# A change to a kernel

A Trainium2 kernel in raw Bass. Each change is traced through the code before it is run; then its result is given, and at the end why.

## The inputs

From the reference program:

~~~python
D_MODEL = 1024
BATCH = 1
SEQ = 512
DEPTH = 2
DEC_BATCH = 8
DEC_SEQ = 1
PAST_LEN = 2048
PAGE_SIZE = 128
D_SSM = D_MODEL // 2
SSM_GROUP = 16
N_GROUPS = D_SSM // SSM_GROUP
SSM_N = 64
N_HEADS = 8
HEAD_DIM = 64
D_ATT = N_HEADS * HEAD_DIM
IDX_HEADS = 8
IDX_DIM = 64
INDEX_TOPK = 256
Q_BLOCK = 32
IDX_SCALE = IDX_DIM ** -0.5 * IDX_HEADS ** -0.5
ATT_SCALE = HEAD_DIM ** -0.5
D_FF = 2816
EPS = 1e-6
IN_WIDTHS = (D_SSM, D_ATT, D_ATT, D_ATT, IDX_HEADS * IDX_DIM, IDX_DIM, IDX_HEADS, D_MODEL, D_MODEL)
IN_WIDTH = sum(IN_WIDTHS)
kernel_name = "hybrid_s5_dsa_macaron_decode_step"
_gather_rows = jax.vmap(lambda rows, ids: rows[ids])
~~~

The reference program's inputs, by name, type and shape:

~~~text
x_prompt: float32 [1, 512, 1024]
x_sample: float32 [8, 1, 1024]
cache_k: float32 [2, 160, 128, 8, 64]
cache_v: float32 [2, 160, 128, 8, 64]
cache_idx_k: float32 [2, 160, 128, 64]
state_ssm_re: float32 [2, 8, 32, 64]
state_ssm_im: float32 [2, 8, 32, 64]
page_table: int32 [8, 16]
c_prompt: float32 [1, 1024]
c_sample: float32 [8, 1024]
mod_w: float32 [2, 1024, 9216]
mod_b: float32 [2, 9216]
norm_pre: float32 [2, 3, 1024]
norm_post: float32 [2, 3, 1024]
ffn1_in: float32 [2, 1024, 5632]
ffn1_out: float32 [2, 2816, 1024]
w_in: float32 [2, 1024, 4680]
ssm_log_dt: float32 [2, 32]
ssm_a_re: float32 [2, 32, 64]
ssm_a_im: float32 [2, 32, 64]
ssm_b_re: float32 [2, 32, 64, 16]
ssm_b_im: float32 [2, 32, 64, 16]
ssm_c_re: float32 [2, 32, 16, 64]
ssm_c_im: float32 [2, 32, 16, 64]
ssm_d: float32 [2, 512]
glu_w: float32 [2, 512, 1024]
glu_v: float32 [2, 512, 1024]
w_branch_attn: float32 [2, 512, 1024]
w_out: float32 [2, 1024, 1024]
ffn2_in: float32 [2, 1024, 5632]
ffn2_out: float32 [2, 2816, 1024]
~~~

## The kernel

This version passes the check below. Parts that the changes do not touch are left out, as marked.

~~~python
import concourse.bass as bass
import concourse.mybir as mybir
import numpy as np
FP32 = mybir.dt.float32
FP32R = mybir.dt.float32r
BF16 = mybir.dt.bfloat16
I32 = mybir.dt.int32
ALU = mybir.AluOpType
ACT = mybir.ActivationFunctionType
AX = mybir.AxisListType
P = 128
EPS = 1e-6
BIG = 1e30
CAUSAL_FILL = -3.0e38
# ... lines 15 to 17 left out
        self.eng, self.sem, self.n, self.off = eng, sem, 0, None
# ... lines 19 to 24 left out
    def step(self, ins):
        self(ins)
        self.wait()
    def rolled(self, trips, per, body, first=0):
        n0 = self.n
        if trips - first > 1:
            with self.eng.Fori(first, trips - 1) as i:
                self.off = (i - first) * per if first else i * per
                body(i)
                assert self.n == n0 + per, (self.n - n0, per)
            self.off = None
            self.n = n0 + (trips - 1 - first) * per
        n1 = self.n
        body(trips - 1)
        assert self.n == n1 + per, (self.n - n1, per)
class Chunk:
    def __init__(self, base, shift, elems, in_place=False):
        self.slot, self.shift, self.elems, self.base, self.in_place = base % 4, shift, elems, base, in_place
    def number(self, plus=0):
        return self.base + plus if self.shift is None else self.shift + (self.base + plus)
# ... lines 45 to 47 left out
def build(nc, io, dims):
    (L, T, DEC, DM, DFF, DSSM, GC, NG, NS, H, HD, IH, IDX, PAST, PAGE, NPHYS, TOPK_P, TOPK_S) = dims
    KD = DM // P
    TOK = T + DEC
    HALF = TOK // 2
    TT = T // P
# ... lines 54 to 58 left out
    DA = H * HD
    HPAD = TOK
# ... lines 61 to 64 left out
    LC = 4
    BLK = 8 * P
# ... lines 67 to 72 left out
    phases, evicts_a, evicts_d = {}, {}, {}
    c = a = d = 0
    for name, chunks, elems, ea, ed in (
            ('mod', 4 * MOD_FIRST, BLK, MOD_FIRST, MOD_FIRST),
            ('f1i0', 4 * FH[0], BLK, FH[0], FH[0]), ('f1o0', 16, FH[0] // 2 * P, 8, 0),
# ... lines 78 to 90 stand in the diff
        return phases['qi'][0] <= base < phases['f2i0'][0]
    def chunk(name, j, i=0, stride=0):
        base = phases[name][0] + j
        if type(i) is int:
            base += i * stride
            return Chunk(base, None, sizes[base], in_place(base)) if base < CHUNKS else None
        return Chunk(base, i * stride, sizes[base], in_place(base))
    def sb(name, shape, dt=FP32):
        return nc.alloc_sbuf_tensor(name, shape, dt)
    x_at = (nc.sbuf_base + 31) // 32 * 32
    if x_at > nc.sbuf_base:
        nc.alloc_sbuf_tensor("align", [P, x_at - nc.sbuf_base], mybir.dt.uint8)
    xT = sb("xT", [P, KD, TOK])
    h_at = (nc.sbuf_base + 31) // 32 * 32
    h_hi = nc.alloc_sbuf_tensor("h_hi", [P, KD, HPAD], FP32R)
    l_at = (nc.sbuf_base + 31) // 32 * 32
    h_lo = nc.alloc_sbuf_tensor("h_lo", [P, KD, HPAD], FP32R)
# ... lines 108 to 113 left out
    ones = sb("ones", [P, P])
    sel18 = sb("sel18", [2 * NC, NC])
    samesample = sb("samesample", [P, P])
    before = sb("before", [P, P])
    pick_at = (nc.sbuf_base + 31) // 32 * 32
    pick = sb("pick", [DEC, DEC, P])
    spread = sb("spread", [DEC, P])
# ... lines 121 to 145 left out
    tmpn = nr("tmpn", [P, 2, TOK])
    hf = nr("hf", [P, 2, TOK])
    sq = nr("sq", [P, 2, TOK])
# ... lines 149 to 154 stand in the diff
    v_s = mr("v_s", [KIW, DA])
    qs_at = mr.at
    q_s = mr("q_s", [DEC, DA])
# ... lines 158 to 168 left out
    def over(name, shape, at, dt=FP32):
        return nc.alloc_sbuf_tensor_at(name, shape, dt, offset=at)
# ... lines 171 to 174 left out
    w_hi = over("w_hi", [P, 4, BLK], ring0 + 4 * BLK * 4, FP32R)
# ... lines 176 to 179 left out
    def lows(ch):
        return lo_over if ch.in_place else lo_apart
# ... lines 182 to 195 left out
    gT = mix("gT", [P, 2 * KD, TOK])
# ... lines 197 to 199 left out
    y_hi = over("y_hi", [P, KD // 2, TOK], u_at, FP32R)
# ... lines 201 to 203 left out
    y_lo = mix("y_lo", [P, KD // 2, TOK], FP32R)
# ... lines 205 to 229 left out
    qs = sq_("qs", [P, 2, DEC, IH])
    wdg = sq_("wdg", [DEC, DEC, IH])
# ... lines 232 to 235 left out
    mix.at = kk_at + LC * 2 * GC * 4 * 2
    knb = sk_("knb", [NS, P])
# ... lines 238 to 246 left out
    S = mix("S", [P, PAGE + 1])
# ... lines 248 to 272 left out
    cg = tail("cg", [P, 4])
    gi = tail("gi", [P, 2 * DEC], I32)
    vb = tail("vb", [P, 2, 2 * DEC])
    nsel8 = tail("nsel8", [P, DEC])
    assert tail.at <= ca_at
    tail.at = ca_at
# ... lines 279 to 282 left out
    eq = tail("eq", [P, PAGE + 1])
    gt = over("gt", [P, PAGE + 1], fin_at)
    sl = over("sl", [P, PAGE + 1], counting_at)
# ... lines 286 to 288 left out
    mx_hi = mx("mx_hi", [P, KD, TOK], FP32R)
    mx_lo = mx("mx_lo", [P, KD, TOK], FP32R)
    ar = Region(x_at, x_at + KD * TOK * 4)
    bias_at = ar.at
    bias = ar("bias", [P, TT, T])
    score_at = ar.at
# ... lines 295 to 301 left out
    ex = over("ex", [P, 2, T], lg_at + 2 * T * 4)
    K_BUFS = 3
# ... lines 304 to 310 stand in the diff
    ay = Region(qi_at, ylo_at)
    Lg = ay("Lg", [P, DEC, 2, H])
# ... lines 313 to 315 left out
    of_sample = ay("of_sample", [DEC * H, DEC])
    dg64 = ay("dg64", [DEC * H, DEC * H])
# ... lines 318 to 323 stand in the diff
    PS = nc.alloc_psum_tensor("PS", [P, 4, 2, 512])
    sems = {}
    def sem(name):
        if name not in sems:
            sems[name] = nc.alloc_semaphore(name)
        return sems[name]
# ... lines 330 to 412 left out
    hi_done, lo_done, chunk_used = sem("hi_done"), sem("lo_done"), sem("chunk_used")
    ev_a, ev_d = sem("ev_a"), sem("ev_d")
    act_own, dve_own = sem("act_own"), sem("dve_own")
    vec_in, vec_turned, vec_ready = sem("vec_in"), sem("vec_turned"), sem("vec_ready")
# ... lines 417 to 424 stand in the diff
                            'w_branch_attn', 'w_out')}
    kout_sent = [sem(f"kout_sent{q}") for q in range(2)]
# ... lines 427 to 455 stand in the diff
    w_turned, nk_used = sem("w_turned"), sem("nk_used")
    mod_added, exd_zeroed, heads_masked, att_s_done = (sem(n) for n in ("mod_added", "exd_zeroed", "heads_masked", "att_s_done"))
# ... lines 458 to 466 left out
    def trips(eng, n, body):
        with eng.Fori(0, n - 1) as i:
            body(i)
        body(n - 1)
    def layer(l):
        lds = bass.ds(l, 1)
        def rows_of(name, k0, nk, col, width):
            return W[name][lds, k0 * P if type(k0) is int else 0:(k0 + nk) * P if type(k0) is int else nk * P,
                           bass.ds(col, width)].rearrange("a (k p) n -> p (a k) n", p=P)
# ... lines 476 to 478 left out
        with nc.Block() as block:
            @block.sync
            def _(sp):
                def load(ch, parts):
                    if in_place(ch.base - 4 if ch.shift is None else ch.base):
                        sp.wait_ge(chunk_used, ch.number(-3))
                    elif ch.shift is not None or ch.base >= 4:
                        sp.wait_ge(lo_done, ch.number(-3))
                    dst = stage[:, ch.slot, 0:ch.elems]
                    sp.dma_start(dst.rearrange("p (k n) -> p k n", k=parts.shape[1]), parts)\
                        .then_inc(stage_full[ch.slot], 16)
# ... lines 490 to 544 left out
                with sp.Fori(0, 2) as i:
# ... lines 546 to 551 stand in the diff
                flat = "a b g n -> (a b g n)"
                out('ssm_re_prompt', finT[0:GP, :], lambda v: v.rearrange(flat).rearrange("(c p) -> c p", p=P), states_sent)
                out('ssm_im_prompt', finT[GP:2 * GP, :], lambda v: v.rearrange(flat).rearrange("(c p) -> c p", p=P), states_sent)
                sp.wait_ge(states_out, 2)
# ... lines 556 to 566 left out
                sp.wait_ge(rows_out, 1)
# ... lines 568 to 586 stand in the diff
            @block.scalar
            def _(act):
                own = Chain(act, act_own)
                def split(ch):
                    if ch is None:
                        return
                    act.wait_ge(stage_full[ch.slot], ch.arrivals())
                    if ch.shift is not None or ch.base >= 4:
                        act.wait_ge(chunk_used, ch.number(-3))
                    nc.scalar.activation(w_hi[:, ch.slot, 0:ch.elems], stage[:, ch.slot, 0:ch.elems], ACT.Copy)\
                        .then_inc(hi_done, 1)
                def std(n):
                    act.wait_ge(sumT_ready, n + 1)
                    own(nc.scalar.activation(stdT[:, 0:TT], PS[:, 3, 1, 16:16 + TT], ACT.Sqrt, bias=eps[:], scale=1.0 / DM))
                    nc.scalar.activation(stdT[0:DEC, TT:TT + 1], PS[0:DEC, 3, 1, 16 + TT:17 + TT], ACT.Sqrt,
                                         bias=eps[0:DEC, :], scale=1.0 / DM).then_inc(std_ready, 1)
# ... lines 603 to 607 left out
                def modulate(j):
                    for k in range(KD):
                        n = j * KD + k
                        act.wait_ge(xn_ready, n + 1)
# ... lines 612 to 619 stand in the diff
# ... lines 620 to 697 left out
                def copy_pair(dst, u, func=ACT.Copy, sem_=ev_a):
                    nc.scalar.activation(dst, PS[:, u, :, 0:HALF], func).then_inc(sem_, 1)
# ... lines 700 to 709 stand in the diff
                    act.wait_ge(c_turned2, 2)
                    for r, scale in enumerate((1.0, -1.0)):
                        nc.scalar.activation(C0[:, r].rearrange("p a b -> p (a b)"), PS[:, 2, r, :], ACT.Copy, scale=scale)\
                            .then_inc(ct_ready, 1)
# ... lines 714 to 720 stand in the diff
                        outputs_turned()
                    act.wait_ge(chunk_used, chunk('qi', u).number(1))
# ... lines 723 to 790 left out
                for u in range(8):
                    split(chunk('qk', u + 2))
                    act.wait_ge(chunk_used, chunk('qk', u).number(1))
                    copy_pair(halves((qT if u < 4 else kT)[:, u % 4:u % 4 + 1, :]), (u + 1) % 2)
# ... lines 795 to 802 stand in the diff
                    nc.scalar.activation(vP[:, t, :], PS[:, 1 + t // 2, t % 2, :], ACT.Copy).then_inc(ev_a, 1)
                nc.scalar.activation(v_s[0:DEC, :], PS[64:KIW, 3, 0, :], ACT.Copy).then_inc(ev_a, 1)
# ... lines 805 to 834 left out
                def exps(n):
# ... lines 836 to 839 left out
                    nc.scalar.activation(ex[:, n % 2, 0:nk], lg[:, n % 2, 0:nk], ACT.Exp, bias=att1[:, 1, n:n + 1],
                                         accum_out=att1[:, 2, n:n + 1]).then_inc(ex_ready, 1)
# ... lines 842 to 847 left out
                def attended(t):
# ... lines 849 to 882 stand in the diff
# ... lines 883 to 896 left out
            def _(pe):
                def mm(out, lhsT, rhs, start=True, stop=True):
                    return nc.tensor.matmul(out, lhsT, rhs, start=start, stop=stop)
# ... lines 900 to 935 left out
                def tile(pair, chunks, rhs, first=0, h_waits=None, between={}, before_rest=None):
                    x_hi, x_lo = rhs
                    total = sum(n for _, _, n, _ in chunks)
                    for ch, k0, n, M in chunks:
                        if k0 and before_rest is not None:
                            before_rest()
                        pe.wait_ge(lo_done, ch.number(1))
                        for k in range(n):
                            if h_waits is not None:
                                pe.wait_ge(h_lo_ready, h_waits + k0 + k + 1)
                            for w, x in ((w_hi, x_hi), (w_hi, x_lo), (lows(ch), x_hi)):
                                for half in range(2):
                                    last = mm(PS[0:M, pair, half, 0:HALF], w[:, ch.slot, k * M:(k + 1) * M],
                                              x[:, first + k0 + k, half * HALF:(half + 1) * HALF],
                                              start=(k0 + k == 0 and w is w_hi and x is x_hi),
                                              stop=(k0 + k == total - 1 and w is not w_hi))
                            if k == n - 1:
                                last.then_inc(chunk_used, 1)
                            if k in between:
                                between[k]()
                def evicted(phase):
                    pe.wait_ge(ev_a, evicts_a[phase])
                    if evicts_d[phase]:
                        pe.wait_ge(ev_d, evicts_d[phase])
# ... lines 960 to 1022 left out
                def parameters_turned():
# ... lines 1024 to 1036 stand in the diff
                            last = turn(PS[:, 2, r, t * P:(t + 1) * P], cx[:, r, t, :], P)
# ... lines 1038 to 1041 left out
                for u in range(4):
                    if u == 0:
# ... lines 1044 to 1050 stand in the diff
                         between={3: outputs_turned} if u == 1 else {})
# ... lines 1052 to 1069 left out
                def new_weights():
                    pe.wait_ge(ev_a, evicts_a['ki'] + 1)
# ... lines 1072 to 1079 stand in the diff
                    pe.wait_ge(pages_in, l * 16 + 16)
# ... lines 1081 to 1182 left out
                for j in range(4):
                    ch = chunk('v', j)
                    pe.wait_ge(lo_done, ch.number(1))
                    for t in range(TT + 1):
                        cols = slice(t * P, (t + 1) * P) if t < TT else slice(TOK - KIW, TOK)
                        out = PS[0:KIW, 3, 0, :] if t == TT else PS[:, 1 + t // 2, t % 2, :]
                        for k in range(2):
                            for w, x in ((w_hi, h_hi), (w_hi, h_lo), (lows(ch), h_hi)):
                                last = mm(out, x[:, 2 * j + k, cols], w[:, ch.slot, k * DA:(k + 1) * DA],
# ... lines 1192 to 1198 stand in the diff
                    last.then_inc(turned, 1)
# ... lines 1200 to 1204 left out
                    last = turn(PS[:, 3, 0, t * KIW:(t + 1) * KIW], kiT[0:KIW, t * P:(t + 1) * P], KIW)
# ... lines 1206 to 1217 stand in the diff
                    for s in range(PAGE // 4):
                        slot = q * (PAGE // 4) + s
# ... lines 1220 to 1251 left out
                def values(n):
# ... lines 1253 to 1256 left out
                    for b in range(t + 1):
# ... lines 1258 to 1270 stand in the diff
                    if n + 2 < len(units_):
                        logits(n + 2)
# ... lines 1273 to 1282 stand in the diff
                turn(PS[0:DEC * H, 1, 1, 0:P], b64[:, 0, :], P).then_inc(mx_turned, 1)
# ... lines 1284 to 1297 left out
                for f in range(4):
# ... lines 1299 to 1311 stand in the diff
                    for u in range(4):
                        pe.wait_ge(ev_a, i * 4 + (evicts_a['wo'] + u - 3))
                        tile(u, [(chunk('wo', u, i, 4), 0, KD, P)], (mx_hi, mx_lo))
# ... lines 1315 to 1320 left out
            def _(dve):
                own = Chain(dve, dve_own)
                def split(ch):
                    if ch is None:
                        return
                    dve.wait_ge(hi_done, ch.number(1))
                    nc.vector.tensor_tensor(lows(ch)[:, ch.slot, 0:ch.elems], stage[:, ch.slot, 0:ch.elems],
                                            w_hi[:, ch.slot, 0:ch.elems].bitcast(FP32), ALU.subtract).then_inc(lo_done, 1)
# ... lines 1329 to 1468 left out
                def V(i):
                    return sm[:, i, :]
# ... lines 1471 to 1479 left out
                def samples_operands():
# ... lines 1481 to 1490 left out
                    own(nc.vector.tensor_copy(knb[:].rearrange("p (b g) -> p b g", g=NPG),
                                              kiT[0:IDX, T:TOK].unsqueeze(2).to_broadcast([IDX, DEC, NPG])))
# ... lines 1493 to 1501 stand in the diff
                    ts(new2[:, 1:2], lastpage[:], -1.0, 3.0e38, ALU.add, ALU.mult)
# ... lines 1503 to 1536 left out
                def outputs_blocked():
                    dve.wait_ge(ssm_in, SSM_IN)
                    for r in range(2):
                        for q in range(2):
                            i = nc.vector.tensor_scalar(cx[:, r, :, q * NS:(q + 1) * NS], craw[:, r], parity[:, q:q + 1], None, ALU.mult)
                            if q == 0:
# ... lines 1543 to 1553 stand in the diff
                    ts(smi[:], V(4), float(1 / (2 * np.pi)), None, ALU.mult)
# ... lines 1555 to 1561 stand in the diff
                    ts(V(11), V(11), -2.0, 1.0, ALU.mult, ALU.add)
# ... lines 1563 to 1770 left out
                for u in range(8):
# ... lines 1772 to 1777 left out
# ... lines 1778 to 1784 stand in the diff
                own(nc.vector.tensor_copy(q_s[:], PS[0:DEC, 2, 1, :]))
# ... lines 1786 to 1791 left out
                for q in kout_sent:
# ... lines 1793 to 1812 stand in the diff
# ... lines 1813 to 1847 left out
                own.step(nc.vector.reduce_sum(nl[:], prn[:].rearrange("p (h d) -> p h d", d=HD), AX.X))
# ... lines 1849 to 1856 stand in the diff
# ... lines 1857 to 1873 left out
                def attended(t):
# ... lines 1875 to 1890 stand in the diff
                own(nc.vector.reduce_sum(of_sample[:], square.rearrange("p (b h) -> p b h", h=H), AX.X))
# ... lines 1892 to 1923 left out
                nc.vector.tensor_tensor(own_head[:].rearrange("p (h d) -> p h d", d=HD),
                                        PS[0:DEC * H, 0, 0, :].rearrange("p (h d) -> p h d", d=HD),
                                        of_head[:].unsqueeze(2).to_broadcast([DEC * H, H, HD]), ALU.mult).then_inc(heads_masked, 1)
# ... lines 1927 to 1959 stand in the diff
                        split(chunk('wo', u + 2, i, 4))
# ... lines 1961 to 2120 left out
def program(nc, shapes):
    io = {n: nc.dram_tensor(f"in_{n}", s, dt, kind="ExternalInput").ap() for n, (s, dt) in shapes.items()}
    B, T, DM = shapes['x_prompt'][0]
    DEC = shapes['x_sample'][0][0]
    L, NPHYS, PAGE, H, HD = shapes['cache_k'][0]
    IDX = shapes['cache_idx_k'][0][3]
    NG, NS = shapes['state_ssm_re'][0][2:]
    GC = shapes['ssm_b_re'][0][3]
# ... lines 2129 to 2131 left out
    IH = 8
# ... lines 2133 to 2152 left out
~~~

## The check

Each version is built for the chip and then run in the instruction-level simulator with its race detector on. The run must end, and the outputs must be finite and agree with the reference within bounds. A version can fail by a data race, a semaphore race, a deadlock, NaN or inf, wrong values, a read of memory that it has not written, or a refusal by the build. The simulator fills memory that was never written with NaN and refuses most reads of bytes that still belong to an earlier tile. The race detector takes semaphore waits and drains, with what follows from them, as order. Queue order serves between TensorE's matmuls and transposes, except in the row-tile case below; on another engine it does not order a compute instruction's write after an earlier compute instruction's read, whatever the distance. It also counts as data races, when nothing orders them, two engines on one PSUM bank and 32-partition quadrant, reads included; two matmuls from different row tiles of one tiling mode into one bank and quadrant; and two Pool instructions in which different Q7 cores both read or both write the same 16 partitions, the cores being counted from each operand's start partition. A wait on an engine's compute instruction covers its earlier compute instructions. Most reads of SBUF or PSUM bytes last written under another tensor's name are refused, padding included.

## Change 1, to the kernel above

~~~diff
--- before.py
+++ after.py
@@ -78,13 +78,14 @@
             ('f1i1', 4 * FH[1], BLK, FH[1], FH[1]), ('f1o1', 16, FH[1] // 2 * P, 0, 8),
             ('qi', 4, BLK, 4, 0), ('ki', 1, KD * KIW, 1, 0), ('u', 4, BLK, 4, 0), ('gates', 16, BLK, 16, 0),
             ('qk', 8, BLK, 8, 0), ('v', 4, BLK, 5, 0),
-            ('glu', 24, 4 * P, 8, 16), ('wo', 8, BLK, 8, 0),
+            ('glu', 16, 4 * P, 0, 0), ('br', 8, 4 * P, 0, 8), ('wo', 8, BLK, 8, 0),
             ('f2i0', 2 * FH[0], BLK, FH[0], FH[0]), ('f2o0', 16, FH[0] // 2 * P, 8, 0),
             ('f2i1', 2 * FH[1], BLK, FH[1], FH[1]), ('f2o1', 16, FH[1] // 2 * P, 0, 8)):
         phases[name] = (c, chunks, elems)
         evicts_a[name], evicts_d[name] = a, d
         c, a, d = c + chunks, a + ea, d + ed
     CHUNKS = c
+    q_hold = nc.dram_tensor("q_hold", (DEC, DA), FP32, kind="Internal").ap()
     x_hold = nc.dram_tensor("x_hold", (P, KD * TOK), FP32, kind="Internal").ap()
     sizes = [e for (_, n, e) in phases.values() for _ in range(n)]
     def in_place(base):
@@ -149,6 +150,7 @@
     ssum = nr("ssum", [P, TOK])
     diag = nr("diag", [P, TT, P])
     mr = Region(arena0, norm_end)
+    ki_at = mr.at
     kiT = mr("kiT", [P, TOK])
     kiD = mr("kiD", [P, TOK])
     vs_at = mr.at
@@ -304,7 +306,8 @@
     ROWS = 2 * DA * 4
     kv = [over(f"kv{i}", [P, 2, DA], at) for i, at in enumerate((
         kv0_at, l_at, l_at + ROWS, bias_at, bias_at + ROWS, lg_at, lg_at + ROWS, rv_at))]
-    prk = over("prk", [P, 2, DA], score_at)
+    prk = over("prk", [P, 2, DA], ki_at)
+    qb = over("qb", [P, 4, DA], score_at)
     Exd = over("Exd", [P, (2 * DEC + 2) * DEC * H], score_at)
     own_head = over("own_head", [DEC * H, DA], kout_at)
     prn = over("prn", [DEC, DA], kout_at)
@@ -318,6 +321,7 @@
     m64 = ay("m64", [DEC * H, 1])
     nl = ay("nl", [DEC, H])
     dgr = ay("dgr", [P, 2, P])
+    sg = ay("sg", [P, 2, HALF])
     nld = ay("nld", [DEC, DEC, H])
     pnd = ay("pnd", [DEC, DEC, H])
     sample_beside = {6 + 3 * b: b for b in range(DEC)}
@@ -417,8 +421,8 @@
     rows_copied, rows_turned = sem("rows_copied"), sem("rows_turned")
     sq_ready, sq_added, sumT_ready = sem("sq_ready"), sem("sq_added"), sem("sumT_ready")
     std_ready, diag_ready, rstd_ready = sem("std_ready"), sem("diag_ready"), sem("rstd_ready")
-    xn_ready, hf_ready, h_hi_ready, h_lo_ready, hs_ready = (sem(n) for n in (
-        "xn_ready", "hf_ready", "h_hi_ready", "h_lo_ready", "hs_ready"))
+    xn_ready, h_hi_ready, h_lo_ready, hs_ready = (sem(n) for n in (
+        "xn_ready", "h_hi_ready", "h_lo_ready", "hs_ready"))
     x_ready = sem("x_ready")
     hid_hi_ready, hid_lo_ready = sem("hid_hi_ready"), sem("hid_lo_ready")
     W = {n: io[n] for n in ('mod_w', 'ffn1_in', 'ffn1_out', 'ffn2_in', 'ffn2_out', 'w_in', 'glu_w', 'glu_v',
@@ -427,29 +431,31 @@
     (out_done, kout_ready, rows_out, turned, ssm_in, states_out, att_s_ready) = (
         sem(n) for n in ("out_done", "kout_ready", "rows_out", "turned", "ssm_in", "states_out",
                          "att_s_ready"))
-    (dt_ready, mag_asked, mag_ready, sin_asked, sin_ready, par_turned, h0_turned, h0_ready, cx_ready, bx_ready, c_turned2,
-     b_turned, bt_ready, ct_ready, e_ready, bu_ready, m_ready, w_ready, p_ready, c_done, yv_ready, y_hi_ready,
+    (dt_ready, angles_asked, mag_ready, sin_ready, raw_turned, h0_ready, cx_ready, bx_ready, c_turned2,
+     b_turned, bt_ready, ct_ready, bu_ready, m_ready, w_ready, p_ready, c_done, yv_ready, y_hi_ready,
      snew_ready, ys_done, st_turned) = (sem(n) for n in (
-         "dt_ready", "mag_asked", "mag_ready", "sin_asked", "sin_ready", "par_turned", "h0_turned", "h0_ready", "cx_ready",
-         "bx_ready", "c_turned2", "b_turned", "bt_ready", "ct_ready", "e_ready", "bu_ready", "m_ready",
+         "dt_ready", "angles_asked", "mag_ready", "sin_ready", "raw_turned", "h0_ready", "cx_ready",
+         "bx_ready", "c_turned2", "b_turned", "bt_ready", "ct_ready", "bu_ready", "m_ready",
          "w_ready", "p_ready", "c_done", "yv_ready", "y_hi_ready", "snew_ready", "ys_done", "st_turned"))
     (powers_ready, ca_ready, kk_done, t4_copied, t4_ready, s_ready, fin_ready, y_lo_ready, zeros_ready, pool_step) = (
         sem(n) for n in ("powers_ready", "ca_ready", "kk_done", "t4_copied", "t4_ready", "s_ready", "fin_ready",
                          "y_lo_ready", "zeros_ready", "pool_step"))
     SSM_IN = 16 * 9
     bl_ready = sem("bl_ready")
+    q_held, qb_in = sem("q_held"), [sem(f"qb_in{q}") for q in range(4)]
+    glu_used, sig_ready, part_ready = sem("glu_used"), sem("sig_ready"), sem("part_ready")
     x_spilled, x_back, states_sent = sem("x_spilled"), sem("x_back"), sem("states_sent")
     (idx_done, rl_ready, rl_used, causal_done, bias0, lg_done, neg_ready, ex_ready, pt_turned, pt_ready,
      pv_done, att_hi, att_lo) = (sem(n) for n in (
          "idx_done", "rl_ready", "rl_used", "causal_done", "bias0", "lg_done", "neg_ready", "ex_ready", "pt_turned", "pt_ready", "pv_done", "att_hi", "att_lo"))
     k_in, v_in = ([sem(f"{n}{q}") for q in range(N)] for n, N in (("k_in", K_BUFS), ("v_in", DEC)))
-    (page_rows_ready, pages_in, smp_ready, wd_done, nk_done, kt_turned, kt_ready, sc_done, sc_used, cnt_ready, tot_ready,
-     cmp_ready, cmp_summed, sel_ready, sel_summed, rv_ready, oh_ready, oh_used, gi_ready, qb_done, kg_used, vg_used,
+    (page_rows_ready, pages_in, smp_ready, first_scored, kt_turned, kt_ready, sc_done, sc_used, cnt_ready, tot_ready,
+     lanes_ready, lanes_summed, rv_ready, oh_ready, oh_used, gi_ready, kg_used, vg_used,
      nl_ready, nl_spread, mx_ready, mx_turned, mx_spread, sm_ready, es_done, es_ready, es_summed, pall_ready, att_s_hi,
      mixf_ready, mx_hi_ready, mx_lo_ready) = (sem(n) for n in (
-         "page_rows_ready", "pages_in", "smp_ready", "wd_done", "nk_done", "kt_turned", "kt_ready", "sc_done", "sc_used",
-         "cnt_ready", "tot_ready", "cmp_ready", "cmp_summed", "sel_ready", "sel_summed", "rv_ready", "oh_ready", "oh_used",
-         "gi_ready", "qb_done", "kg_used", "vg_used", "nl_ready", "nl_spread", "mx_ready", "mx_turned", "mx_spread",
+         "page_rows_ready", "pages_in", "smp_ready", "first_scored", "kt_turned", "kt_ready", "sc_done", "sc_used",
+         "cnt_ready", "tot_ready", "lanes_ready", "lanes_summed", "rv_ready", "oh_ready", "oh_used",
+         "gi_ready", "kg_used", "vg_used", "nl_ready", "nl_spread", "mx_ready", "mx_turned", "mx_spread",
          "sm_ready", "es_done", "es_ready", "es_summed", "pall_ready", "att_s_hi", "mixf_ready", "mx_hi_ready",
          "mx_lo_ready"))
     dgr_ready = sem("dgr_ready")
@@ -546,6 +552,9 @@
                     units('qk', 4, 'w_in', i * (4 * P) + W_Q, i, 4)
                 for j in range(4):
                     load(chunk('v', j), rows_of('w_in', 2 * j, 2, W_V, DA))
+                def glu_pair(m):
+                    for q, name in enumerate(('glu_w', 'glu_v')):
+                        load(chunk('glu', 2 * m + q), rows_of(name, 0, KD // 2, m * P, P))
                 def out(name, src, view, sent=out_done):
                     sp.dma_start(view(io[name][lds]), src).then_inc(sent, 16)
                 sp.wait_ge(states_out, 1)
@@ -568,19 +577,34 @@
                 out('k_sample', k_s[:], lambda v: v.rearrange("a b t h d -> (a b t) (h d)"))
                 out('kidx_prompt', kiout[:], lambda v: v.rearrange("a b (t p) d -> p (a b t) d", p=P))
                 out('kidx_sample', w_s[:, 0:IDX], lambda v: v.rearrange("a b t d -> (a b t) d"))
+                sp.dma_start(q_hold, q_s[:]).then_inc(q_held, 16)
+                glu_pair(0)
+                glu_pair(1)
+                def query(b):
+                    if b >= 4:
+                        sp.wait_ge(kg_used, b - 3)
+                    sp.dma_start(qb[:, b % 4, :], q_hold[b:b + 1, :].partition_broadcast(P)).then_inc(qb_in[b % 4], 16)
+                sp.wait_ge(gi_ready, 1)
+                sp.wait_ge(q_held, 16)
+                for b in range(4):
+                    query(b)
+                glu_pair(2)
+                glu_pair(3)
+                for m in range(4, KD):
+                    query(m)
+                    glu_pair(m)
+                def branch(m):
+                    load(chunk('br', m), rows_of('w_branch_attn', 0, KD // 2, m * P, P))
+                for m in range(3):
+                    branch(m)
                 sp.wait_ge(out_done, 16 * 5)
                 sp.wait_ge(states_sent, 16 * 4)
                 for q in kout_sent:
                     sp.wait_ge(q, 16 * (TT // 2))
-                def branches(i):
-                    for m in range(4):
-                        for q, name in enumerate(('glu_w', 'glu_v', 'w_branch_attn')):
-                            load(chunk('glu', 3 * m + q, i, 12), rows_of(name, 0, KD // 2, (i * 4 + m) * P, P))
-                        if type(i) is int and i == m == 0:
-                            sp.wait_ge(att_s_ready, 1)
-                            sp.dma_start(xT[:].rearrange("p k n -> p (k n)"), x_hold).then_inc(x_back, 16)
-                branches(0)
-                branches(1)
+                sp.wait_ge(att_s_ready, 1)
+                sp.dma_start(xT[:].rearrange("p k n -> p (k n)"), x_hold).then_inc(x_back, 16)
+                for m in range(3, KD):
+                    branch(m)
                 with sp.Fori(0, 2) as i:
                     units('wo', 4, 'w_out', i * (4 * P), i, 4)
                 ffn(2)
@@ -612,8 +636,7 @@
                         if n >= 2:
                             act.wait_ge(h_lo_ready, n - 1)
                         a, b = preA[:, j, k, 0:1], modT[:, (3 * j) * KD + k, 0:1]
-                        nc.scalar.activation(hf[:, n % 2, 0:T], tmpn[:, n % 2, 0:T], ACT.Identity, bias=b, scale=a)\
-                            .then_inc(hf_ready, 1)
+                        nc.scalar.activation(hf[:, n % 2, 0:T], tmpn[:, n % 2, 0:T], ACT.Identity, bias=b, scale=a)
                         nc.scalar.activation(h_hi[:, k, 0:T], tmpn[:, n % 2, 0:T], ACT.Identity, bias=b, scale=a)\
                             .then_inc(h_hi_ready, 1)
                 split(chunk('mod', 0))
@@ -700,10 +723,10 @@
                 def halves(t):
                     return t.rearrange("p a (b n) -> p (a b) n", b=2)
                 def magnitudes():
-                    act.wait_ge(mag_asked, 1)
+                    act.wait_ge(angles_asked, 1)
                     nc.scalar.activation(sm[:, 6, :], sm[:, 3, :], ACT.Exp, scale=float(LC))
                     nc.scalar.activation(sm[:, 5, :], sm[:, 3, :], ACT.Exp).then_inc(mag_ready, 1)
-                    act.wait_ge(sin_asked, 1)
+                    act.wait_ge(angles_asked, 2)
                     nc.scalar.activation(sm[:, 9, :], sm[:, 8, :], ACT.Sin)
                     nc.scalar.activation(sm[:, 10, :], sm[:, 8, :], ACT.Sin, scale=0.5).then_inc(sin_ready, 1)
                 def outputs_turned():
@@ -714,7 +737,7 @@
                 for u in range(4):
                     split(chunk('qi', u + 2))
                     if u == 0:
-                        act.wait_ge(h0_turned, 1)
+                        act.wait_ge(raw_turned, 1)
                         nc.scalar.activation(h0T[:].rearrange("p a b -> p (a b)"), PS[:, 1, 1, 0:2 * P], ACT.Copy).then_inc(h0_ready, 1)
                         magnitudes()
                     if u == 2:
@@ -795,8 +818,7 @@
                     if u == 0:
                         y_upper(3)
                 for j in range(4):
-                    if j < 2:
-                        split(chunk('v', j + 2))
+                    split(chunk('v', j + 2))
                 act.wait_ge(fin_ready, 4)
                 act.wait_ge(chunk_used, chunk('v', 3).number(1))
                 for t in range(TT):
@@ -849,34 +871,34 @@
                     act.wait_ge(pv_done, (t + 1) * H)
                     nc.scalar.activation(h_hi[:, 4:8, t * P:(t + 1) * P], PS[:, 2, t % 2, :].rearrange("p (f q) -> p f q", f=4),
                                          ACT.Copy).then_inc(att_hi, 1)
+                def sigmoids(m):
+                    act.wait_ge(chunk_used, chunk('glu', 2 * m + 1).number(1))
+                    if m:
+                        act.wait_ge(part_ready, m)
+                    nc.scalar.activation(sg[:], PS[:, 3, :, 0:HALF], ACT.Sigmoid).then_inc(sig_ready, 1)
                 exps(0)
                 for n in range(NU):
                     if n + 1 < NU:
                         exps(n + 1)
                     turned_out(n)
+                    if n % 2 == 0:
+                        split(chunk('glu', n // 2 + 2))
+                    if n % 4 == 0 and n:
+                        sigmoids(n // 4 - 1)
                     if n % H == 2 and n > H:
                         attended(n // H - 1)
                 attended(TT - 1)
+                sigmoids(KD - 1)
                 act.wait_ge(sm_ready, 1)
                 nc.scalar.activation(Ex[:], Ex[:], ACT.Exp, scale=HD ** -0.5)
                 nc.scalar.activation(b64[:, 3, :], b64[:, 3, :], ACT.Exp, scale=HD ** -0.5).then_inc(es_done, 1)
                 act.wait_ge(att_s_done, 1)
                 last = nc.scalar.activation(h_hi[:, 4:8, T:TOK], PS[:, 1, 0, 0:4 * DEC].rearrange("p (f b) -> p f b", b=DEC), ACT.Copy)
                 last.then_inc(att_s_hi, 1)
-                split(chunk('glu', 0))
-                split(chunk('glu', 1))
-                def branch_tiles(i):
-                    for m in range(4):
-                        for q in range(3):
-                            split(chunk('glu', 3 * m + q + 2, i, 12))
-                        act.wait_ge(chunk_used, chunk('glu', 3 * m + 1, i, 12).number(1))
-                        act.wait_ge(ev_d, i * 8 + (evicts_d['glu'] + 2 * (m - 1)))
-                        nc.scalar.activation(tmpn[:, m % 2, :].rearrange("p (b n) -> p b n", b=2),
-                                             PS[:, (3 * m + 1) % 4, :, 0:HALF], ACT.Sigmoid).then_inc(ev_a, 1)
-                        act.wait_ge(mixf_ready, i * 4 + (m + 1))
-                        nc.scalar.activation(mx_hi[:, bass.ds(i * 4 + m, 1), :], sq[:, m % 2:m % 2 + 1, :], ACT.Copy)\
-                            .then_inc(mx_hi_ready, 1)
-                trips(act, 2, branch_tiles)
+                for m in range(KD):
+                    split(chunk('br', m + 2))
+                    act.wait_ge(mixf_ready, m + 1)
+                    nc.scalar.activation(mx_hi[:, m:m + 1, :], sq[:, m % 2:m % 2 + 1, :], ACT.Copy).then_inc(mx_hi_ready, 1)
                 def out_tiles(i):
                     for u in range(4):
                         split(chunk('wo', u + 2, i, 4))
@@ -1024,13 +1046,13 @@
                     pe.wait_ge(ssm_in, SSM_IN)
                     for r in range(2):
                         last = turn(PS[:, 1, 1, r * P:(r + 1) * P], h0raw[:, r, :], P)
-                    last.then_inc(h0_turned, 1)
+                    last.then_inc(raw_turned, 1)
                     pe.wait_ge(dt_ready, 1)
                     for q, bank in enumerate(((2, 1), (2, 0), (1, 0))):
                         last = turn(PS[:, bank[0], bank[1], 0:GP], praw[32 * q:32 * q + GP, :], GP, 32 * q)
-                    last.then_inc(par_turned, 1)
+                    last.then_inc(raw_turned, 1)
                 def outputs_turned():
-                    pe.wait_ge(mag_asked, 1)
+                    pe.wait_ge(angles_asked, 1)
                     for r in range(2):
                         pe.wait_ge(cx_ready, r + 1)
                         for t in range(4):
@@ -1044,7 +1066,7 @@
                         evicted('qi')
                     if u == 1:
                         pe.wait_ge(h0_ready, 1)
-                        pe.wait_ge(mag_asked, 1)
+                        pe.wait_ge(angles_asked, 1)
                     if u >= 2:
                         pe.wait_ge(ev_a, evicts_a['qi'] + u - 1)
                     tile(u % 2, [(chunk('qi', u), 0, KD, P)], (h_hi, h_lo), h_waits=KD if u == 0 else None,
@@ -1072,8 +1094,8 @@
                     turn(PS[0:DEC, 2, 0, 0:KIW], kiT[0:KIW, T:TOK], KIW).then_inc(w_turned, 1)
                 def new_keys():
                     pe.wait_ge(smp_ready, 1)
-                    mm(PS[:, 3, 0, 0:DEC * IH], spread[:], wdg[:].rearrange("p b h -> p (b h)")).then_inc(wd_done, 1)
-                    mm(PS[:, 3, 1, 0:DEC * IH], knb[:], qs[0:IDX, 0].rearrange("p b h -> p (b h)")).then_inc(nk_done, 1)
+                    mm(PS[:, 3, 0, 0:DEC * IH], spread[:], wdg[:].rearrange("p b h -> p (b h)")).then_inc(first_scored, 1)
+                    mm(PS[:, 3, 1, 0:DEC * IH], knb[:], qs[0:IDX, 0].rearrange("p b h -> p (b h)")).then_inc(first_scored, 1)
                 def first_slots():
                     pe.wait_ge(nk_used, 1)
                     pe.wait_ge(ct_ready, 2)
@@ -1192,7 +1214,7 @@
                                           start=(j == 0 and k == 0 and w is w_hi and x is h_hi),
                                           stop=(j == 3 and k == 1 and w is not w_hi))
                     last.then_inc(chunk_used, 1)
-                evicted('glu')
+                evicted('br')
                 for t in range(TT):
                     for f in range(4):
                         last = turn(PS[:, t // 2, t % 2, f * P:(f + 1) * P], kT[:, f, t * P:(t + 1) * P], P)
@@ -1206,12 +1228,12 @@
                 last.then_inc(turned, 1)
                 pe.wait_ge(kout_ready, TT)
                 pe.wait_ge(rows_out, 1)
-                pe.wait_ge(cmp_ready, 1)
+                pe.wait_ge(lanes_ready, 1)
                 mm(PS[:, 2, 0, 4:5], samesample[:], cg[:, 0:1])
-                mm(PS[:, 2, 0, 5:6], before[:], cg[:, 1:2]).then_inc(cmp_summed, 1)
-                pe.wait_ge(sel_ready, 1)
+                mm(PS[:, 2, 0, 5:6], before[:], cg[:, 1:2]).then_inc(lanes_summed, 1)
+                pe.wait_ge(lanes_ready, 2)
                 mm(PS[:, 2, 0, 8:9], before[:], cg[:, 2:3])
-                mm(PS[:, 2, 0, 16:16 + DEC], ones[:], nsel8[:]).then_inc(sel_summed, 1)
+                mm(PS[:, 2, 0, 16:16 + DEC], ones[:], nsel8[:]).then_inc(lanes_summed, 1)
                 def one_hots(q):
                     pe.wait_ge(rv_ready, 1)
                     pe.wait_ge(oh_ready, q + 1)
@@ -1258,13 +1280,22 @@
                         last = mm(PS[rows_of_head(h), 2, t % 2, h // 2 * P:(h // 2 + 1) * P], vP[:, b, h * HD:(h + 1) * HD],
                                   pT[:, n % 2, b * P:(b + 1) * P], start=(b == 0), stop=(b == t))
                     last.then_inc(pv_done, 1)
-                def spread_query(b):
-                    if b >= 2:
-                        pe.wait_ge(kg_used, b - 1)
-                    mm(PS[:, 3, b % 2, :], pick[:, b, :], q_s[:]).then_inc(qb_done, 1)
+                def fill(f):
+                    m, q = divmod(f, 4)
+                    which, half = q // 2, q % 2
+                    ch = chunk('glu', 2 * m + which)
+                    if which:
+                        pe.wait_ge(glu_used, m + 1)
+                    elif m:
+                        pe.wait_ge(sig_ready, m)
+                    pe.wait_ge(lo_done, ch.number(1))
+                    for k in range(KD // 2):
+                        for w, x in ((w_hi, y_hi), (w_hi, y_lo), (lows(ch), y_hi)):
+                            last = mm(PS[:, 3, half, 0:HALF], w[:, ch.slot, k * P:(k + 1) * P], x[:, k, half * HALF:(half + 1) * HALF],
+                                      start=(k == 0 and w is w_hi and x is y_hi), stop=(k == KD // 2 - 1 and w is not w_hi))
+                    if half:
+                        last.then_inc(chunk_used, 1)
                 pe.wait_ge(rl_ready, (TT - 1) * IH)
-                spread_query(0)
-                spread_query(1)
                 logits(0)
                 logits(1)
                 for n in range(len(units_)):
@@ -1273,10 +1304,10 @@
                     turn_scaled(n)
                     if n:
                         values(n - 1)
-                    if n - 2 in sample_beside and sample_beside[n - 2] + 2 < DEC:
-                        spread_query(sample_beside[n - 2] + 2)
+                    fill(n)
                 values(len(units_) - 1)
                 pe.wait_ge(att_lo, TT)
+                pe.wait_ge(sig_ready, KD)
                 pe.wait_ge(nl_ready, 1)
                 mm(PS[:, 1, 0, 0:DEC * H], ones[0:DEC, :], nld[:].rearrange("p b h -> p (b h)")).then_inc(nl_spread, 1)
                 pe.wait_ge(mx_ready, 1)
@@ -1299,13 +1330,10 @@
                     last = mm(PS[:, 1, 0, f * DEC:(f + 1) * DEC], own_head[:, f * P:(f + 1) * P], of_sample[:])
                 last.then_inc(att_s_done, 1)
                 pe.wait_ge(att_s_ready, 1)
-                with pe.Fori(0, 2) as i:
-                    ea, ed = evicts_a['glu'], evicts_d['glu']
-                    for v in range(12):
-                        pe.wait_ge(ev_a, i * 4 + (ea + (v - 2) // 3))
-                        pe.wait_ge(ev_d, i * 8 + (ed + (v - 4) // 3 + (v - 6) // 3 + 2))
-                        tile(v % 4, [(chunk('glu', v, i, 12), 0, KD // 2, P)], (h_hi, h_lo) if v % 3 == 2 else (y_hi, y_lo),
-                             first=KD // 2 if v % 3 == 2 else 0)
+                for v in range(KD):
+                    if v >= 4:
+                        pe.wait_ge(ev_d, evicts_d['br'] + v - 3)
+                    tile(v % 4, [(chunk('br', v), 0, KD // 2, P)], (h_hi, h_lo), first=KD // 2)
                 evicted('wo')
                 pe.wait_ge(mx_lo_ready, KD)
                 with pe.Fori(0, 2) as i:
@@ -1493,9 +1521,9 @@
                     own.wait()
                     dve.sem_inc(smp_ready, 1)
                 def new_keys():
-                    dve.wait_ge(wd_done, 1)
+                    dve.wait_ge(first_scored, 1)
                     own.step(nc.vector.tensor_copy(wd[:], PS[:, 3, 0, 0:DEC * IH]))
-                    dve.wait_ge(nk_done, 1)
+                    dve.wait_ge(first_scored, 2)
                     nc.vector.scalar_tensor_tensor(nkw[:], PS[:, 3, 1, 0:DEC * IH], 0.0, wd[:], ALU.max, ALU.mult).then_inc(nk_used, 1)
                     dve.wait_ge(nk_used, 1)
                     own.step(nc.vector.reduce_sum(new2[:, 0:1], nkw[:], AX.X))
@@ -1543,11 +1571,11 @@
                                 own(i)
                         i.then_inc(cx_ready, 1)
                 def angles():
-                    dve.wait_ge(par_turned, 1)
+                    dve.wait_ge(raw_turned, 2)
                     for q, bank in enumerate(((2, 1), (2, 0), (1, 0))):
                         own(nc.vector.tensor_copy(sm[:, q, :], PS[:, bank[0], bank[1], 0:GP]))
                     own.wait()
-                    nc.vector.tensor_tensor(V(3), V(2), V(0), ALU.mult).then_inc(mag_asked, 1)
+                    nc.vector.tensor_tensor(V(3), V(2), V(0), ALU.mult).then_inc(angles_asked, 1)
                     tt(V(4), V(2), V(1), ALU.mult)
                     C1 = 6.28125
                     C2 = 2 * np.pi - C1
@@ -1555,7 +1583,7 @@
                     own.step(nc.vector.tensor_copy(V(7), smi[:]))
                     stt(V(8), V(7), -C1, V(4), ALU.mult, ALU.add)
                     stt(V(8), V(7), float(-C2), V(8), ALU.mult, ALU.add)
-                    nc.vector.tensor_scalar(V(8), V(8), 3.1415925, -3.1415925, ALU.min, ALU.max).then_inc(sin_asked, 1)
+                    nc.vector.tensor_scalar(V(8), V(8), 3.1415925, -3.1415925, ALU.min, ALU.max).then_inc(angles_asked, 1)
                 def doubled_angles():
                     dve.wait_ge(sin_ready, 1)
                     tt(V(11), V(10), V(10), ALU.mult)
@@ -1778,7 +1806,7 @@
                     if u == 3:
                         sample_rows()
                     selection_step(17 + 2 * u)
-                for j in range(2):
+                for j in range(4):
                     split(chunk('v', j + 2))
                 dve.wait_ge(turned, TT + 1)
                 own(nc.vector.tensor_copy(k_s[:], PS[0:DEC, 2, 0, :]))
@@ -1793,20 +1821,20 @@
                     dve.wait_ge(q, 16 * (TT // 2))
                 least = cand[:].bitcast(FP32)
                 own(nc.vector.tensor_scalar(gt[:], S[:], least, 0.0, ALU.is_gt, ALU.add, accum_out=cg[:, 0:1]))
-                nc.vector.tensor_scalar(eq[:], S[:], least, 0.0, ALU.is_equal, ALU.add, accum_out=cg[:, 1:2]).then_inc(cmp_ready, 1)
-                dve.wait_ge(cmp_ready, 1)
+                nc.vector.tensor_scalar(eq[:], S[:], least, 0.0, ALU.is_equal, ALU.add, accum_out=cg[:, 1:2]).then_inc(lanes_ready, 1)
+                dve.wait_ge(lanes_ready, 1)
                 one_wide = ones[:, 0:1].to_broadcast([P, PAGE + 1])
                 own(nc.vector.tensor_tensor_scan(rk[:], one_wide, eq[:], 0.0, ALU.mult, ALU.add))
-                dve.wait_ge(cmp_summed, 1)
+                dve.wait_ge(lanes_summed, 1)
                 ts(cg[:, 3:4], PS[:, 2, 0, 4:5], -1.0, K, ALU.mult, ALU.add)
                 own.step(nc.vector.tensor_scalar(rk[:], rk[:], PS[:, 2, 0, 5:6], cg[:, 3:4], ALU.add, ALU.is_le))
                 tt(sl[:], eq[:], rk[:], ALU.mult)
                 tt(sl[:], sl[:], gt[:], ALU.add)
                 own(nc.vector.tensor_scalar(nsel8[:], owner[:], sl[:, PAGE:PAGE + 1], None, ALU.mult))
-                nc.vector.reduce_sum(cg[:, 2:3], sl[:], AX.X).then_inc(sel_ready, 1)
-                dve.wait_ge(sel_ready, 1)
+                nc.vector.reduce_sum(cg[:, 2:3], sl[:], AX.X).then_inc(lanes_ready, 1)
+                dve.wait_ge(lanes_ready, 2)
                 own.step(nc.vector.tensor_tensor_scan(rk[:], one_wide, sl[:], 0.0, ALU.mult, ALU.add))
-                dve.wait_ge(sel_summed, 1)
+                dve.wait_ge(lanes_summed, 2)
                 stt(gt[:], rk[:], PS[:, 2, 0, 8:9], sl[:], ALU.add, ALU.mult)
                 own(nc.vector.tensor_scalar(vb[:, 1, 0:DEC], PS[:, 2, 0, 16:16 + DEC], -1.0, BIG, ALU.add, ALU.mult))
                 x = gt[:, 0:PAGE]
@@ -1849,8 +1877,8 @@
                 nc.vector.tensor_tensor(nld[:], nl[:].unsqueeze(1).to_broadcast([DEC, DEC, H]), eye8, ALU.mult).then_inc(nl_ready, 1)
                 def key_logits(b):
                     dve.wait_ge(k_in[b % K_BUFS], arrived(b, K_BUFS))
-                    dve.wait_ge(qb_done, b + 1)
-                    nc.vector.tensor_tensor(prk[:], kv[b % K_BUFS][:], PS[:, 3, b % 2, :].unsqueeze(1).to_broadcast([P, 2, DA]), ALU.mult)\
+                    dve.wait_ge(qb_in[b % 4], 16 * (b // 4 + 1))
+                    nc.vector.tensor_tensor(prk[:], kv[b % K_BUFS][:], qb[:, b % 4, :].unsqueeze(1).to_broadcast([P, 2, DA]), ALU.mult)\
                         .then_inc(kg_used, 1)
                     dve.wait_ge(kg_used, b + 1)
                     own.step(nc.vector.reduce_sum(Lg[:, b], prk[:].rearrange("p c (h d) -> p c h d", d=HD), AX.X))
@@ -1875,16 +1903,34 @@
                     dve.wait_ge(att_hi, t + 1)
                     nc.vector.tensor_tensor(h_lo[:, 4:8, t * P:(t + 1) * P], PS[:, 2, t % 2, :].rearrange("p (f q) -> p f q", f=4),
                                             h_hi[:, 4:8, t * P:(t + 1) * P].bitcast(FP32), ALU.subtract).then_inc(att_lo, 1)
+                def halves_of(t):
+                    return t.rearrange("p a (b n) -> p (a b) n", b=2)
+                def gated_by_gate(m):
+                    dve.wait_ge(chunk_used, chunk('glu', 2 * m).number(1))
+                    g = halves_of(gT[:, m:m + 1, :])
+                    nc.vector.tensor_tensor(g, g, PS[:, 3, :, 0:HALF], ALU.mult).then_inc(glu_used, 1)
+                def gated_by_sigmoid(m):
+                    dve.wait_ge(sig_ready, m + 1)
+                    dve.wait_ge(glu_used, m + 1)
+                    g = halves_of(gT[:, m:m + 1, :])
+                    nc.vector.tensor_tensor(g, g, sg[:], ALU.mult).then_inc(part_ready, 1)
                 lowered(0)
                 for n in range(TT * H):
                     if n + 1 < TT * H:
                         lowered(n + 1)
                     scaled_diagonal(n)
+                    if n % 2 == 0:
+                        split(chunk('glu', n // 2 + 2))
+                    if n % 4 == 2:
+                        gated_by_gate(n // 4)
+                    if n % 4 == 1 and n > 4:
+                        gated_by_sigmoid(n // 4 - 1)
                     if n in sample_beside:
                         key_logits(sample_beside[n])
                     if n % H == 4 and n > H:
                         attended(n // H - 1)
                 attended(TT - 1)
+                gated_by_sigmoid(KD - 1)
                 dve.wait_ge(out_done, 16 * 5)
                 square = ident[0:DEC * H, 0:DEC * H]
                 own(nc.vector.reduce_sum(of_head[:], square.rearrange("p (b h) -> p h b", h=H), AX.X))
@@ -1927,33 +1973,18 @@
                 dve.wait_ge(att_s_hi, 1)
                 nc.vector.tensor_tensor(h_lo[:, 4:8, T:TOK], PS[:, 1, 0, 0:4 * DEC].rearrange("p (f b) -> p f b", b=DEC),
                                         h_hi[:, 4:8, T:TOK].bitcast(FP32), ALU.subtract).then_inc(att_s_ready, 1)
-                split(chunk('glu', 0))
-                split(chunk('glu', 1))
-                def branch_tiles(i):
-                    ea, ed = evicts_a['glu'], evicts_d['glu']
-                    for m in range(4):
-                        for q in range(3):
-                            split(chunk('glu', 3 * m + q + 2, i, 12))
-                        def two(t):
-                            return t.rearrange("p (b n) -> p b n", b=2)
-                        dve.wait_ge(ev_a, i * 4 + (ea + m + 1))
-                        nc.vector.tensor_tensor(two(hf[:, 0]), two(tmpn[:, m % 2]), PS[:, 3 * m % 4, :, 0:HALF], ALU.mult)\
-                            .then_inc(ev_d, 1)
-                        dve.wait_ge(ev_d, i * 8 + (ed + 2 * m + 1))
-                        own.step(nc.vector.tensor_tensor(hf[:, 0:1], hf[:, 0:1], gT[:, bass.ds(i * 4 + m, 1), :], ALU.mult))
-                        dve.wait_ge(chunk_used, chunk('glu', 3 * m + 2, i, 12).number(1))
-                        nc.vector.tensor_tensor(two(hf[:, 1]), PS[:, (3 * m + 2) % 4, :, 0:HALF],
-                                                halves_of(gT[:, bass.ds(i * 4 + (m + KD), 1), :]), ALU.mult).then_inc(ev_d, 1)
-                        dve.wait_ge(ev_d, i * 8 + (ed + 2 * m + 2))
-                        nc.vector.tensor_tensor(sq[:, m % 2], hf[:, 0], hf[:, 1], ALU.add).then_inc(mixf_ready, 1)
-                        dve.wait_ge(mixf_ready, i * 4 + (m + 1))
-                        dve.wait_ge(mx_hi_ready, i * 4 + (m + 1))
-                        at = bass.ds(i * 4 + m, 1)
-                        nc.vector.tensor_tensor(mx_lo[:, at, :], sq[:, m % 2:m % 2 + 1], mx_hi[:, at, :].bitcast(FP32),
-                                                ALU.subtract).then_inc(mx_lo_ready, 1)
-                def halves_of(t):
-                    return t.rearrange("p a (b n) -> p (a b) n", b=2)
-                own.rolled(2, 4, branch_tiles)
+                for m in range(KD):
+                    split(chunk('br', m + 2))
+                    dve.wait_ge(chunk_used, chunk('br', m).number(1))
+                    nc.vector.tensor_tensor(hf[:, m % 2, :].rearrange("p (b n) -> p b n", b=2), PS[:, m % 4, :, 0:HALF],
+                                            halves_of(gT[:, m + KD:m + KD + 1, :]), ALU.mult).then_inc(ev_d, 1)
+                    dve.wait_ge(ev_d, evicts_d['br'] + m + 1)
+                    dve.wait_ge(part_ready, KD)
+                    nc.vector.tensor_tensor(sq[:, m % 2], hf[:, m % 2], gT[:, m, :], ALU.add).then_inc(mixf_ready, 1)
+                    dve.wait_ge(mixf_ready, m + 1)
+                    dve.wait_ge(mx_hi_ready, m + 1)
+                    nc.vector.tensor_tensor(mx_lo[:, m:m + 1, :], sq[:, m % 2:m % 2 + 1], mx_hi[:, m:m + 1, :].bitcast(FP32),
+                                            ALU.subtract).then_inc(mx_lo_ready, 1)
                 clear_sum()
                 def out_tiles(i):
                     for u in range(4):
~~~

### Trace

1. Hunks in order.
- Phases: `glu` becomes 16 chunks with evictions 0/0, and `br` is new with 8 chunks and 0/8. DRAM `q_hold` is added.
- Buffers: `ki_at` marks `kiT`. `prk` moves to `ki_at`, `qb` [P,4,DA] sits at `score_at`, and `sg` [P,2,HALF] joins region `ay`.
- Semaphores: `hf_ready` goes. Merged ones are `angles_asked`, `raw_turned`, `first_scored`, `lanes_ready`, `lanes_summed`. New ones are `q_held`, `qb_in0..3`, `glu_used`, `sig_ready`, `part_ready`.
- SP: `q_s` goes to `q_hold`, followed by `glu_pair`, `query` and `branch` loads. The `x_hold` reload moves.
- ACT: merged waits; `split(chunk('v', j + 2))` now runs for all four j; `sigmoids`; splits inside the head loop; a `br` loop.
- PE: merged waits, `evicted('br')`, `fill(n)` on PSUM pair 3, `sig_ready` wait, eight `br` tiles.
- DVE: merged waits, four `v` splits, `qb` operand, `gated_by_gate`, `gated_by_sigmoid`, `br` loop.

2. Counts. `glu`+`br` is 24 chunks, as before, so later chunk bases stay. Later eviction bases drop by 8 on `ev_a` and by 8 on `ev_d`. ACT's removed sigmoid was the 8 `ev_a` increments. DVE drops from 16 `ev_d` increments to 8, one per m. `evicts_d['wo']` = `evicts_d['br']` + 8 agrees.

3. Merged semaphores. `raw_turned` is raised twice by PE: 1 for the state turn and 2 for the parameters. ACT waits for 1 and DVE for 2. `angles_asked` is raised by DVE at `V(3)` and at the clamp of `V(8)`. `first_scored`, `lanes_ready` and `lanes_summed` each have one raising engine, in order. Can a level be met by the wrong increment? One producer queue completes its own increments in order, so no. Dropping `hf_ready` leaves `h_hi_ready` as a later increment on the same ACT queue, which covers the earlier `hf` write.

4. PSUM pair 3 in the loop. TT=4 and H=8 give 32 units, and `fill(f)` covers m=0..7 with four fills each. For m=0, fills 0 and 1 write both halves of the gate product and raise `chunk_used`. DVE at n=2 reads and raises `glu_used` to 1. Fill 2 waits `glu_used` 1. Fill 3 ends chunk 1; ACT at n=4 waits for that and raises `sig_ready` to 1. Fill 4 waits `sig_ready` 1. Middle trip, m=4: fill 16 waits `sig_ready` 4, raised by `sigmoids(3)` at ACT n=16. That follows `turned_out(16)`, whose PE turn precedes fill 16. Last: fill 31, then `sigmoids(7)`, and PE waits `sig_ready` 8 before reusing banks. Every bank handover has a wait.

5. `sg` reuse: `sigmoids(m)` waits `part_ready` m. DVE raises m at n=4m+1 through `gated_by_sigmoid(m-1)`, and ACT asks at n=4m+4. DVE waits both `sig_ready` and `glu_used` before its in-place multiply. The capacity of `ay` rests on omitted lines and is left open.

6. Splits inside the loop: n=0 gives glu 2, n=26 gives glu 15, and n=28 and n=30 give br 0 and br 1. The `br` loop then splits br 2..7 and wo 0, 1. This presumes that glu 0 and glu 1 were split earlier. They are: by the widened loops, `for j in range(4): split(chunk('v', j + 2))`. Phase `v` has 4 chunks, so j=2 gives v base+4, which is glu 0, and j=3 gives glu 1. Neither is None, since base < CHUNKS.

7. When does the glu 0 load get issued? ACT's split begins `act.wait_ge(stage_full[ch.slot], ch.arrivals())`. The body of `arrivals` is left out, but glu 0 has to be counted as arrived in its slot, and its load raises that semaphore. The only loads of `glu` are calls of `glu_pair`, a name new in this diff, and its first call is `glu_pair(0)` after the `q_hold` store. On SP that follows `sp.wait_ge(rows_out, 1)`, then the `k_sample` and `kidx` stores. No earlier SP line loads it.

8. Who raises `rows_out`? The line is left out, so its place is bounded by its users. SP waits for it before sending `k_s[:]`. PE waits for it before writing `PS[:, 2, 0, 4:5]`, the bank that holds the turned k rows copied by `own(nc.vector.tensor_copy(k_s[:], PS[0:DEC, 2, 0, :]))`. So it stands for the evicted k and q rows. On DVE those copies come after the four splits and `dve.wait_ge(turned, TT + 1)`.

9. Could those copies run before glu 0 is loaded? DVE's `split(glu 0)` waits `hi_done`, raised by ACT's split of glu 0. ACT waits for the load. So DVE stops at j=2, before `k_s`.

10. A second chain closes the same ring. ACT stops at j=2, before `nc.scalar.activation(vP[:, t, :], ...)` and `v_s`, which are the five `ev_a` increments of phase `v`. PE, after the v tiles, calls `evicted('br')`, which needs `evicts_a['br']` = `evicts_a['glu']`, a value that includes those five. PE therefore never issues the k turns, `turned` never reaches TT+1, and the rows for `k_s` and `q_s` never exist. Even if another engine raised `rows_out`, the rows it reports would depend on those turns.

11. Did the earlier code have the ring? ACT split only for j<2 there, giving v 2 and v 3, whose loads SP issues in the `v` loop ahead of the `rows_out` wait. DVE did the same. The splits of glu 0 and glu 1 stood after `att_s_ready`. The widened range moved them ahead of the event that SP awaits.

12. Remaining places. `qb[:, b % 4]` reuse for b=4 waits `kg_used` 1, and DVE waits `qb_in[b % 4]` at 16*(b//4+1), so one DMA is in flight per semaphore, as the Trainium skill's DMA page advises. `qb` is 8192 bytes at `score_at`; its neighbours are in omitted lines. `prk` takes 4096 of the 4160 bytes of `kiT` and `kiD`, whose PE reads come before the head loop. In the `br` loop, `hf[:, m % 2]` and `sq[:, m % 2]` reuse follows waits on `mixf_ready`, `mx_hi_ready` and DVE's own `ev_d`. Tile v≥4 waits `evicts_d['br']` + v-3.

13. Weighing. The ring is SP on `rows_out`, DVE on `hi_done` for glu 0, ACT on `stage_full` for glu 0, and PE on `ev_a` for the v evictions. It involves no timing and is met in layer 0 before any of the new attention-loop work. The open overlays of `qb` and `sg` would matter only later, save for a region assertion at build. The forecast is that the run stops in a deadlock right after the v projection.

Verdict before the run: it deadlocks (chance of passing: 4 in 100).

### Result

The version deadlocked.

~~~text
DeadlockException: Deadlock detected!
simulate(): machine quiescent with 11 timeline(s) still parked — deadlock:
  Core 0: ACT waits for SP, SP waits for ACT.
  The program has branches, so an instruction said to be still to come may never run.
  Core 0: ACT is stuck at I-2562 (EventSemaphore, just before kernel.py:620): stage_full1 (Sem109) is 736 and must be >= 752. SP I-401 (DMACopy, kernel.py:494) adds 16 on each pass of its loop, and SP is stuck in that loop at I-14257; 29 more instructions would add to it.
  Core 0: SP is stuck at I-14257 (FusedRegOps, just before kernel.py:568): kout_ready (Sem140) is 0 and must be >= 1. ACT I-2575 (Activation, kernel.py:831) would add 1, but comes 10 instructions after I-2562, where ACT is stuck; 3 more instructions would add to it.
  Core 0: PE is stuck at I-7565 (EventSemaphore, just before kernel.py:1044): ev_a (Sem115) is 70 and must be >= 75. ACT I-1491 (Activation, kernel.py:656) adds 1 on each pass of its loop, and ACT is stuck in that loop at I-2562; 80 more instructions would ad
~~~

## Trying a fix

Steps 7 and 10 found it. ACT lacks `stage_full1` 752, likely the first `glu` load; PE lacks the five v evictions, `ev_a` 70 against 75. SP already stops at `kout_ready` 0, before `rows_out`. The splits must follow those evictions yet precede `fill(0)`, on both engines.

~~~diff
--- before.py
+++ after.py
@@ -818,5 +818,5 @@
                     if u == 0:
                         y_upper(3)
-                for j in range(4):
+                for j in range(2):
                     split(chunk('v', j + 2))
                 act.wait_ge(fin_ready, 4)
@@ -877,4 +877,6 @@
                         act.wait_ge(part_ready, m)
                     nc.scalar.activation(sg[:], PS[:, 3, :, 0:HALF], ACT.Sigmoid).then_inc(sig_ready, 1)
+                split(chunk('glu', 0))
+                split(chunk('glu', 1))
                 exps(0)
                 for n in range(NU):
@@ -1807,5 +1809,5 @@
                         sample_rows()
                     selection_step(17 + 2 * u)
-                for j in range(4):
+                for j in range(2):
                     split(chunk('v', j + 2))
                 dve.wait_ge(turned, TT + 1)
@@ -1915,4 +1917,6 @@
                     g = halves_of(gT[:, m:m + 1, :])
                     nc.vector.tensor_tensor(g, g, sg[:], ALU.mult).then_inc(part_ready, 1)
+                split(chunk('glu', 0))
+                split(chunk('glu', 1))
                 lowered(0)
                 for n in range(TT * H):
~~~

ACT can now evict v and the k rows before it needs a `glu` chunk, so SP can reach `glu_pair(0)`. Both engines still split chunks in order, and the loop's first split remains `glu` 2. Tracing loads, fills and splits through 32 units shows no new ring. The doubled `qb` at `score_at`, written by DMA after `gi_ready`, may race with a left-out user of those bytes, and that is the main risk. Chance of passing: 62 in 100.

The patched version passed the check.

The run confirms that the ring is gone; no chip ran it. The patch cures it and gives up the widened `v` loops' early splits. "The splits must follow those evictions" is stricter than the printed waits: `glu_pair(0)` issued right after the `v` loads, ahead of SP's output waits, would also feed the early splits. Left-out lines could add waits to it. The feared `qb` race was a guess at left-out lines, and no race was reported. The four edits were tested only together.

## Why change 1 failed

The rule comes from the code: an in-order queue must not wait for a load whose issuer waits for that queue's later work. In the kernel before the change, ACT and DVE split only v 2 and v 3 at this point, and the `glu` 0 and 1 splits came after the sample attention. A chip would hang too, since the cycle is made of semaphore waits and needs no timing; not run there.

The trace in hindsight. The forecast of a deadlock was right. Steps 6, 7 and 10 decided it, and they hold. The message names slot 1: every phase ahead of `glu` except `ki` has a multiple of four chunks, so `glu` 0 has slot 1, while `v` 2 and `v` 3 have slots 3 and 0.

Step 13 is false in "SP on `rows_out`": SP stopped on `kout_ready`, which ACT raises, so the edge back to ACT is direct. Step 11 is false for ACT in "stood after `att_s_ready`": ACT's splits of `glu` 0 and 1 followed the activation that raises `att_s_hi`, which comes before `att_s_ready`; only DVE's followed `att_s_ready`.

Step 8 read the meaning of `rows_out` from its users because its producer is left out, and steps 9 and 10 leaned on it. The `arrivals` body and the space of `qb` and `sg` were also unprinted. The patched version keeps both buffers and passes, so the simulator's check of those doubts is met; it settles nothing about a chip.

To carry over. When a prefetch split is moved earlier on a consumer queue, find the load that feeds it on the issuing queue and check that no wait ahead of that load needs work the consumer does after the split.
